# A change to a kernel

A Trainium2 kernel in raw Bass. Each change is traced through the code before it is run; then its result is given, and at the end why.

## The inputs

From the reference program:

~~~python
D_MODEL = 1024
BATCH = 1
SEQ = 256
DEPTH = 1
HEAD_DIM = 64
NSA_HEADS = 8
NSA_KV_HEADS = 2
NSA_GROUP = NSA_HEADS // NSA_KV_HEADS
SB_HEADS = 8
CMP_BLOCK = 32
CMP_STRIDE = 16
CMP_HIDDEN = HEAD_DIM
SEL_BLOCK = 64
SEL_TOPK = 16
WINDOW = 512
NSA_QBLOCK = 64
SB_QBLOCK = 128
N_BUCKETS = 32
MAX_DISTANCE = 128
D_FF = 4 * D_MODEL
EPS = 1e-6
FORCED_BONUS = 1e4
NEG_BLOCK = -1e9
NEG_LOGIT = -1e30
Q_A_W = NSA_HEADS * HEAD_DIM
KV_A_W = NSA_KV_HEADS * HEAD_DIM
GATE_A_W = NSA_HEADS * 3
SB_W = SB_HEADS * HEAD_DIM
IN_SPLITS = (Q_A_W, KV_A_W, KV_A_W, KV_A_W, KV_A_W, KV_A_W, KV_A_W, GATE_A_W, SB_W, SB_W, SB_W, D_MODEL, D_MODEL)
IN_WIDTH = Q_A_W + 6 * KV_A_W + GATE_A_W + 3 * SB_W + 2 * D_MODEL
MEM_LEN = 256
CHUNK = 128
SG_GROUPS = 8
SG_GROUP_DIM = 64
SG_WIDTH = SG_GROUPS * SG_GROUP_DIM
MLA_HEADS = 8
MLA_NOPE = 64
MLA_ROPE = 32
MLA_V = 64
MLA_QK = MLA_NOPE + MLA_ROPE
MLA_Q_RANK = 384
MLA_KV_RANK = 256
MLA_WIDTH = MLA_HEADS * MLA_V
MEM_HEADS = 4
COL_U = 0
def setup_inputs(seed=0):
    out = dict(first_inputs(seed))
    for name, value in second_inputs(seed + 1).items():
        if name != "x":
            out[name + "_2"] = value
    return out
def setup_inputs(seed=0):
    import zlib
    import numpy as np
    out = dict(_drawn_inputs(seed))
    spreads = {}
    factors = {'rel_bias': 3.27,
     'norm1_g': 8.0,
     'norm2_g': 5.325,
     'cmp_k_w1': 3.374,
     'cmp_k_w2': 3.211,
     'q_norm_g': 8.0,
     'k_norm_g': 8.0,
     'ffn1_norm_2': 2.901,
     'mix_norm_2': 2.846,
     'b_gate_2': 21.573,
     'sg_ln_g_2': 39.058,
     'sg_ln_b_2': 64.0,
     'mla_cq_norm_2': 8.0,
     'mla_ckv_norm_2': 8.0,
     'mla_q_norm_2': 8.0,
     'mla_k_norm_2': 8.0,
     'mem_norm_2': 8.0,
     'mem_q_norm_2': 8.0,
     'mem_k_norm_2': 8.0,
     'ffn2_norm_2': 10.623,
     'sg_b_2': 6.536}
    for name, (base, spread) in spreads.items():
        noise = np.random.default_rng([zlib.crc32(name.encode()), seed]).standard_normal(out[name].shape)
        drawn = base * np.exp(spread * noise) if base else spread * noise
        out[name] = __import__('jax').numpy.asarray(drawn.astype(out[name].dtype))
    for name, factor in factors.items():
        out[name] = (out[name] * factor).astype(out[name].dtype)
    return out
~~~

## The kernel

This version passes the check below. Parts that the changes do not touch are left out, as marked.

~~~python
from contextlib import ExitStack
import numpy as np
import concourse.bass as bass
from concourse import mybir
F32 = mybir.dt.float32
F32R = mybir.dt.float32r
I32 = mybir.dt.int32
ACT = mybir.ActivationFunctionType
ALU = mybir.AluOpType
AX = mybir.AxisListType
P = 128
T = 256
TT = T // P
D = 1024
KD = D // P
# ... lines 16 to 31 left out
SQ = 3
# ... lines 33 to 164 left out
MATRICES = ["ones", "ident", "halves", "neg_suffix", "neg_ones", "before", "not_before", "spread",
# ... lines 166 to 168 left out
def shape_constants():
# ... lines 170 to 173 left out
    m[MAT["ones"]] = 1
# ... lines 175 to 233 left out
def later_proj_names():
# ... lines 235 to 243 left out
    out += [f"cq{b}" for b in range(3)] + [f"ckv{b}" for b in range(2)] + ["kr"] + [f"qm{b}" for b in range(4)]
# ... lines 245 to 261 left out
def later_attn_names():
# ... lines 263 to 266 left out
    out += ["ss_cq", "ss_ckv"] + [f"ss_qm{b}" for b in range(3)] + ["sv0", "sv1", "ss_qm3"]
# ... lines 268 to 284 left out
def build(nc, stream, ada, c_d, x_t, mem_t, cols_d, mats_d, buckets_d, table_d, pos_d, cmp_w2_d,
# ... lines 286 to 288 left out
    with ExitStack() as ctx:
        def sb(name, shape, dt=F32):
            return ctx.enter_context(nc.sbuf_tensor(name, shape, dt))
        def sem(name):
            return ctx.enter_context(nc.semaphore(name))
# ... lines 294 to 300 left out
        def R(ap):
            return bass.AP(rounded_view[ap.tensor.name], ap.offset, ap.ap)
# ... lines 303 to 313 left out
        mod = sb("mod", [P, 48])
        mats = sb_split("mats", [P, len(MATRICES), P])
        ident_rounded = sb("ident_rounded", [P, P], F32R)
        cols = sb("cols", [P, N_COLS])
        half_bias = sb("half_bias", [P, 24])
        x = sb("x", [P, KD, T])
        u_both = sb_split("u", [P, 2 * KD, T])
        u, u_lo = u_both[:, 0::2, :], u_both[:, 1::2, :]
        body = sb_split("body", [P, 64, T])
        shared, wide = body[:, 0:32, :], body[:, 32:64, :]
        hidden, hidden_lo = body[:, 0::2, :], body[:, 1::2, :]
        raw, raw_lo = hidden[:, KF2:KF2 + KD, :], hidden_lo[:, KF2:KF2 + KD, :]
        pair_k = shared[:, 0:8, :]
        pair_q = shared[:, 8:16, :]
        bias = shared[:, 16:24, :]
        attn_a, attn_b = shared[:, 24:28, :], shared[:, 28:32, :]
        attn_c = bias[:, 0:4, :]
        k_squares = bias[:, 4:8, :]
        mem_hi, mem_lo = shared[:, 4:12, :], bias
        attn_a_lo1, attn_b_lo1 = pair_k[:, 0:4, :], pair_q[:, 4:8, :]
        attn_a_lo2, attn_c_lo2 = pair_q[:, 0:4, :], bias[:, 4:8, :]
        cmp_sb = attn_a[0:CMP_ROWS, 0, :].rearrange("p (w c) -> p w c", w=2)
        cmp_w2 = attn_a[:, 1, :].rearrange("p (w c) -> p w c", w=2)
        gates, merged = wide[:, 0:24, :], wide[:, 24:32, :]
# ... lines 338 to 343 stand in the diff
        part = sb("part", [P, 2, T])
        mem_k = sb("mem_k", [P, 4, T])
        mem_v = sb("mem_v", [P, TT, 512])
        qa = sb("qa", [P, 4, T])
        kcat = sb_split("kcat", [P, 2, 528])
        attn_b_lo2 = flat(kcat[:, :, :])[:, 0:1024].rearrange("p (b t) -> p b t", t=T)
        vcat = sb("vcat", [P, TT, 2, 2, P])
        cmp_exp = sb("cmp_exp", [P, 2, 16])
        cmp_turned = sb("cmp_turned", [P, 2, 16])
        cmp_k = sb("cmp_k", [P, 4, 16])
        pair_v = sb("pair_v", [P, TT, 8, P])
        bias_cmp = sb("bias_cmp", [P, 8, TT, N_CMP])
        lines = sb("lines", [P, 1024])
        buckets, bias_line, sg_b = lines[0:33, 0:512], lines[0:8, 512:1024], lines[0:1, :]
        vcmp = lines[:, 0:256].rearrange("p (s c) -> p s c", s=2)
        table = sb("table", [33, 8])
        gate_exp = sb("gate_exp", [P, TT, 24])
        gate_t = sb("gate_t", [P, 8, 6])
        sbw = flat(wide[:, 12:24, :]).rearrange("p (a b c) -> p a b c", a=2, b=4)
        logit = flat(wide[:, 24:32, :]).rearrange("p (a b) -> p a b", a=2)
        nsa_weights = [flat(wide[:, 28:32, :]), flat(wide[:, 24:28, :])]
        ada_flat = flat(ada_acc[:, :, :])
        latent_lo = wide[:, 24:29, :]
        latent = ada_flat[:, 0:1280].rearrange("p (b t) -> p b t", t=T)
# ... lines 368 to 383 left out
        spare += [flat(bias[:, 0:4, :]), flat(bias[:, 4:8, :]), flat(attn_b), flat(qa[:, :, :]), flat(mem_v[:, :, :])]
# ... lines 385 to 404 left out
        squares_ready, k_squares_ready = sem("squares_ready"), sem("k_squares_ready")
        raw_rounded, raw_ready = sem("raw_rounded"), sem("raw_ready")
        row_squares_ready, row_rinv_ready = sem("row_squares_ready"), sem("row_rinv_ready")
        row_gathering, row_gathered = sem("row_gathering"), sem("row_gathered")
        rinv_ready, normed = sem("rinv_ready"), sem("normed")
        u_normed, u_rounded, u_ready = sem("u_normed"), sem("u_rounded"), sem("u_ready")
        mod_ready, half_bias_ready = sem("mod_ready"), sem("half_bias_ready")
        gate_t_ready, tanh_ready = sem("gate_t_ready"), sem("tanh_ready")
        cmp_bounded, cmp_exp_ready, gate_exp_ready = sem("cmp_bounded"), sem("cmp_exp_ready"), sem("gate_exp_ready")
        cmp_rinv_ready, cmp_k_ready = sem("cmp_rinv_ready"), sem("cmp_k_ready")
        sb_log_ready, softplus_ready, sb_logits_ready = sem("sb_log_ready"), sem("softplus_ready"), sem("sb_logits_ready")
        logits_ready, weights_raw, weights_ready = sem("logits_ready"), sem("weights_raw"), sem("weights_ready")
        merged_raw, merged_rounded, merged_ready = sem("merged_raw"), sem("merged_rounded"), sem("merged_ready")
        silu_ready = sem("silu_ready")
        gate_scaled, half_copied = sem("gate_scaled"), sem("half_copied")
        def gated_before(before):
            return 0 if before == KF else KF2 - 1
        def halves_before(before):
            return KF - W1_WIDE + (0 if before == KF else 2 * KF2 - 2)
        mask_rounded = sem("mask_rounded")
        lines_cleared = sem("lines_cleared")
        hidden_raw, hidden_rounded, hidden_ready = sem("hidden_raw"), sem("hidden_rounded"), sem("hidden_ready")
        latent_ready, k_pe_ready = sem("latent_ready"), sem("k_pe_ready")
        rope_angle_ready, rope_ready = sem("rope_angle_ready"), sem("rope_ready")
        sg_var_ready, sg_dev_ready, sg_ln_ready = sem("sg_var_ready"), sem("sg_dev_ready"), sem("sg_ln_ready")
        sg_ready = sem("sg_ready")
# ... lines 431 to 436 stand in the diff
            b, k = where[name]
            eng.wait_ge(bank_full[b], k + 1)
        def evacuated(eng, name):
            b, k = where[name]
            eng.wait_ge(bank_free[b], k + 1)
        first_plain = [c[0] for c in stream_chunks()].index("cmp_k_w1") // SLOT
        split_slots = [n for n in range(n_slots) if not first_plain <= n < first_plain + 2 * CMP_CHUNKS // SLOT]
        nth_split = {n: q for q, n in enumerate(split_slots)}
        first_of_pool = nth_split[next(i for i, c in enumerate(stream_chunks()) if c[0] == "w_in" and c[2] == span(C_MB)) // SLOT]
        def by_pool(q):
            return False
        def splits_before(q, pool):
            return sum(by_pool(i) == pool for i in range(q))
        def gathered_blocks(row):
            return KD - 1
        slot_at = {"x_ss": 0, **{f"u{k}": 2 * k for k in range(KD)}}
        def ada_part(j):
            return slice(j * KD, (j + 1) * KD)
        def slot_weights(n):
            return ring[:, n % RING * SLOT * P:(n % RING + 1) * SLOT * P]
        def slot_round(q):
            return rounded[:, q % HALVES * SLOT * P:(q % HALVES + 1) * SLOT * P]
        def splitter(split):
# ... lines 460 to 465 left out
        def bank(name):
            return psum[where[name][0]]
        def free(ins, name):
            ins.then_inc(bank_free[where[name][0]], 1)
        def mat(name):
            return mats[:, MAT[name], :]
# ... lines 472 to 536 left out
        def _(pe):
            at = {"chunk": 0, "owed": 0, "squares": 0}
            def mm(out, lhs, rhs, start=False, stop=False):
                return nc.tensor.matmul(out, lhs, rhs, start=start, stop=stop, skip_group_check=True)
            def claim(name):
                b, k = where[name]
                if k:
                    pe.wait_ge(bank_free[b], k)
                return psum[b]
            def done(ins, name):
                ins.then_inc(bank_full[where[name][0]], 1)
                slot_at[name] = max(at["chunk"] - 1, 0) // SLOT
# ... lines 549 to 570 left out
            def project(name, k, rhs, ready=None):
                ps = claim(name)
# ... lines 573 to 581 left out
                done(ins, name)
            def project_wide(name, k, rhs, ready=None):
                ps = claim(name)
# ... lines 585 to 596 left out
                done(ins, name)
            def project_first(name, rhs, rounded, ready, before, halfway=None):
                ps = claim(name)
# ... lines 600 to 614 left out
                done(ins, name)
            def project_first_two(names, rhs, rounded, ready, before, halfway=None):
                hi, lo = rhs
                ps, weights, chunks = [claim(n) for n in names], [], []
# ... lines 619 to 641 left out
            def project_tokens(names, k, lhs, width, halfway=None, ready=None):
                ps = [claim(n) for n in names]
                hi, lo = lhs
                for i in range(k):
                    if halfway and i == k // 2:
                        halfway()
                    chunk = at["chunk"]
                    w_hi, w_lo = take(width // P)
                    if ready:
                        ready(i)
                    for t in range(TT):
                        at_t = slice(t * P, (t + 1) * P)
                        ins = mm(ps[t][:, 0:width], R(hi[:, i, at_t]), w_hi, i == 0)
                        if t == 0:
                            give_back(ins, chunk)
                        mm(ps[t][:, 0:width], R(hi[:, i, at_t]), w_lo)
                        ins = mm(ps[t][:, 0:width], R(lo[:, i, at_t]), w_hi, stop=i == k - 1)
                        if i == k - 1:
                            done(ins, names[t])
            def sum_squares(name, matrix, n=1):
                ps = claim("ss_" + name)
                for i in range(n):
                    q = at["squares"]
                    at["squares"] += 1
# ... lines 666 to 671 stand in the diff
                pe.wait_ge(latent_squares_summed, 1 if name == "cq" else 2)
                done(mm(ps[:, 0:T], mat("ones"), squares[:, (at["squares"] - n) % SQ, :], True, True), "ss_" + name)
            def sum_gathered(name, row):
                ps = claim(name)
                pe.wait_ge(row_gathered, row - ROW_1 + 1)
                n = gathered_blocks(row)
                mm(ps[:, 0:T], mat("ones"), row_squares[:, n - 1, :], True)
                for i in range(n, KD):
                    pe.wait_ge(row_squares_ready, row * KD + i + 1)
                    ins = mm(ps[:, 0:T], mat("ones"), row_squares[:, i, :], stop=i == KD - 1)
                done(ins, name)
            def sum_x_squares():
                ps = claim("x_ss")
                blocks = [*range(0, 2 * X_PAIRS, 2), *range(2 * X_PAIRS, KD)]
                for n, i in enumerate(blocks):
                    if n < X_PAIRS:
                        pe.wait_ge(x_pairs_summed, n + 1)
                    else:
                        pe.wait_ge(row_squares_ready, i + 1)
                    ins = mm(ps[:, 0:T], mat("ones"), merged[:, i, :], n == 0, n == len(blocks) - 1)
                done(ins, "x_ss")
            u_parts, hidden_parts, mem_parts = (u, u_lo), (hidden, hidden_lo), (mem_hi, mem_lo)
            def keep_warm(n):
                for _ in range(n):
                    mm(psum[WARM_BANK][:, 0:P], mat("ones"), mat("ones"), True, True)
            def spread_c():
                for n, h in enumerate(c_halves):
                    pe.wait_ge(c_silu_ready, n + 1)
                    done(mm(claim(f"c{n}")[:, 0:512], mat("ones"), c_rows[:, h], True, True), f"c{n}")
# ... lines 701 to 706 left out
            done(mm(claim("bias")[0:8, 0:512], table[:, :], buckets[:, :], True, True), "bias")
# ... lines 708 to 712 left out
            def first_tokens(names, k, w_hi, w_lo):
                for t, n in enumerate(names):
# ... lines 715 to 718 left out
                    if k == KD - 1 and len(names) > 1 and n.startswith("vsb"):
                        done(ins, n)
# ... lines 721 to 729 left out
            for n in FIRST_BANKS:
                if opens(n):
                    claim(n)
# ... lines 733 to 756 left out
            project("ga", KD, u_parts)
            project("ks", KD, u_parts)
            ps = claim("mem_ss")
            pe.wait_ge(mem_summed, 3)
            done(mm(ps[:, 0:T], mat("ones"), mem_squares[:, 0, :], True, True), "mem_ss")
            project("kw", KD, u_parts)
            pe.wait_ge(loaded["mats"], 16)
            sum_squares("ks", "halves")
            for b in range(4):
                project(f"qa{b}", KD, u_parts)
                sum_squares(f"qa{b - 1}" if b else "kw", "halves")
            pe.wait_ge(loaded["small"], 48)
            for w, n in enumerate("kv"):
                evacuated(pe, n + "c")
                if n == "v":
                    sum_squares("qa3", "halves")
                name = f"cmp_hid_{n}"
                ps = claim(name)
# ... lines 775 to 782 left out
                done(ins, name)
            def cmp_turn():
                for w, n in enumerate("kv"):
                    evacuated(pe, f"cmp_hid_{n}")
                    ps = claim(f"cmp_turn_{n}")
                    done(mm(ps[:, 0:2 * N_CMP], cmp_sb[:, w, :], mats[0:CMP_ROWS, MAT["spread"], 0:2 * N_CMP],
                            True, True), f"cmp_turn_{n}")
                evacuated(pe, "ga")
                ps = claim("ga_turn")
                for t in range(TT):
                    ins = mm(ps[:, t * 24:(t + 1) * 24], gate_raw[:, t * P:(t + 1) * P], mats[0:24, MAT["ident"], 0:24], t == 0, t == TT - 1)
                done(ins, "ga_turn")
            def cmp_out():
                evacuated(pe, "cmp_turn_k")
                ps = claim("cmp_out_k")
                done(mm(ps[:, 0:N_CMP], cmp_w2[:, 0, :], cmp_turned[:, 0, 0:N_CMP], True, True), "cmp_out_k")
                evacuated(pe, "cmp_turn_v")
                ps = claim("cmp_out_v")
                done(mm(ps[0:N_CMP, 0:P], cmp_turned[:, 1, 0:N_CMP], cmp_w2[:, 1, :], True, True), "cmp_out_v")
            def cmp_sum():
                evacuated(pe, "cmp_out_k")
                done(mm(claim("ss_cmp")[:, 0:N_CMP], mat("halves"), cmp_k[:, 1, 0:N_CMP], True, True), "ss_cmp")
            def sb_scores(b):
                evacuated(pe, f"kb{b}")
                evacuated(pe, f"qb{b}")
                heads = [(2 * b + s, own, claim(f"sbz{2 * b + s}")) for s, own in enumerate((LO, HI))]
                for h, own, ps in heads:
                    mm(ps[:, 0:T], pair_k[own, h, 0:P], pair_q[own, b, :], True)
                for h, own, ps in heads:
                    done(mm(ps[:, T:T + P], pair_k[own, h, P:T], pair_q[own, b, P:T], stop=True), f"sbz{h}")
            def sb_logits(h):
# ... lines 814 to 816 left out
                mm(ps[:, 0:T], mat("neg_suffix"), soft[:, 0:T])
                mm(ps[:, P:T], mat("neg_ones"), soft[:, T:T + P])
                mm(ps[:, T:T + P], mat("neg_suffix"), soft[:, T:T + P])
# ... lines 820 to 822 left out
                masks = R(mat("not_before")).unsqueeze(1).to_broadcast([P, 2, P])
                mm(diagonal, ident_rounded[:, :], masks, stop=True).then_inc(sb_logits_ready, 1)
            def pair_values(b, name, weights):
                ps = claim(name)
# ... lines 827 to 830 left out
                done(ins, name)
# ... lines 832 to 835 left out
            def nsa_scores(b):
# ... lines 837 to 840 left out
                for c in "ba":
                    for i, *_ in heads:
                        claim(f"nsa{i}{c}")
                for i, q0, q1, k in heads:
                    mm(bank(f"nsa{i}b")[:, 0:T], q1, both_tiles(k, 0), True)
                for i, q0, q1, k in heads:
                    done(mm(bank(f"nsa{i}b")[:, T:2 * T], q1, both_tiles(k, P), stop=True), f"nsa{i}b")
                for i, q0, q1, k in heads:
                    mm(bank(f"nsa{i}a")[:, 0:272], q0, k[:, 0:272], True)
                for i, q0, q1, k in heads:
                    done(mm(bank(f"nsa{i}a")[:, 272:288], q1, k[:, T:272], stop=True), f"nsa{i}a")
            def turn_block(ps, at_col, src):
                return nc.tensor.transpose(ps[:, at_col:at_col + P], src, mat("ident"))
            def nsa_turn(i):
                pe.wait_ge(weights_ready, i + 1)
                w = nsa_weights[i % 2]
                for t, c in enumerate("sw"):
                    turn_block(claim(f"nsat{i}{c}")[0:N_CMP], 384, w[:, 768 + 16 * t:768 + 16 * t + N_CMP])
                for br, c in enumerate("sw"):
# ... lines 860 to 863 left out
                    done(turn_block(ps, T, w[:, late + P:late + T]), f"nsat{i}{c}")
            def nsa_values(b):
                name = f"nsao{b}"
                ps = claim(name)
# ... lines 868 to 876 left out
                done(ins, name)
# ... lines 878 to 880 left out
            for h in range(8):
                project(f"ma{h}", KD, u_parts)
# ... lines 883 to 898 left out
            project("mb0", KD, u_parts)
            sb_values(3)
            def up_sb(m):
                project(f"up_sb{m}", 4, (attn_b, attn_b_lo1), (lambda i: evacuated(pe, f"sbo{i}")) if m == 0 else None)
            for i in range(8):
                if i:
                    project(f"mb{i}", KD, u_parts)
# ... lines 906 to 917 left out
            for m in range(KD):
# ... lines 919 to 921 left out
                if m - 1 in MEM_KEYS_AT:
                    sum_squares(f"mem_k{MEM_KEYS_AT[m - 1]}", "ones")
# ... lines 924 to 929 left out
            project_tokens(["mem_v0", "mem_v1"], KD, mem_parts, 512, lambda: sum_squares("mem_k3", "ones"))
            project_first_two(("w1_0", "w1_1"), u_parts, u_rounded, u_ready, ROW_1 * KD)
            for m in range(2, KF):
                (project_wide if m >= W1_WIDE else project)(f"w1_{m}", KD, u_parts)
            for m in range(KD):
                project_wide(f"w2_{m}", KF, hidden_parts, (lambda i: pe.wait_ge(hidden_ready, i + 1)) if m == 0 else None)
            def swiglu(p, row, before):
                project_first_two((f"{p}g0", f"{p}u0"), u_parts, u_rounded, u_ready, row * KD,
                                  lambda: sum_gathered(f"x{row - ROW_1 + 1}_ss", row))
                for m in range(1, KF2):
                    project_wide(f"{p}g{m}", KD, u_parts)
                    project_wide(f"{p}u{m}", KD, u_parts)
                for m in range(KD):
                    (project if row == ROW_4 and m == KD - 1 else project_wide)(
                        f"{p}d{m}", KF2, hidden_parts, (lambda i: pe.wait_ge(hidden_ready, before + i + 1)) if m == 0 else None)
            swiglu("f1", ROW_2, KF)
            raw_parts = (raw, raw_lo)
            project_first("cq0", raw_parts, raw_rounded, raw_ready, 0, lambda: sum_gathered("x3_ss", ROW_3))
            project("cq1", KD, raw_parts)
            project("cq2", KD, raw_parts)
            project_first("ckv0", u_parts, u_rounded, u_ready, ROW_3 * KD)
            project("ckv1", KD, u_parts)
            sum_added("cq", 3)
            project("kr", KD, u_parts)
# ... lines 954 to 968 stand in the diff
                    sum_squares(f"uq{h - 1}", "q_odd" if (h - 1) % 2 else "q_even")
            def sum_k_squares(b):
                for h in (2 * b, 2 * b + 1):
                    pe.wait_ge(k_squares_ready, h + 1)
                    done(mm(claim(f"ss_uk{h}")[:, 0:T], mat("ones"), k_squares[:, 2 * (h % 2) + b % 2, :], True, True),
                         f"ss_uk{h}")
            kv_latent = (latent[:, 3:5, :], latent_lo[:, 3:5, :])
            for b in range(RAW_GATES):
                project(f"uk{b}", 2, kv_latent, (lambda i: pe.wait_ge(latent_ready, 4 + i)) if b == 0 else None)
                if b == 0:
                    sum_squares("uq7", "q_odd")
                project(f"gate{b}", KD, u_parts)
                sum_k_squares(b)
            project_tokens(["uv0", "uv1"], 2, kv_latent, 512)
            for b in range(2):
                project(f"su{b}", KD, u_parts)
            def scores(i):
                if i < 8:
                    ps = claim(f"mla{i}")
                    mm(ps[:, 0:P], pair_q[:, i, 0:P], pair_k[:, i, 0:P], True)
                    done(mm(ps[:, P:384], pair_q[:, i, P:T], pair_k[:, i, :], stop=True), f"mla{i}")
                else:
                    h = i - 8
                    evacuated(pe, f"qm{h}")
                    evacuated(pe, f"mem_k{h}")
                    ps = claim(f"mem{h}")
                    mm(ps[:, 0:T], qa[:, h, 0:P], mem_k[:, h, :], True)
                    done(mm(ps[:, T:2 * T], qa[:, h, P:T], mem_k[:, h, :], stop=True), f"mem{h}")
            def turn(i):
                pe.wait_ge(weights_ready, 8 + i + 1)
                w = logit[:, 1 - i % 2, :]
                if i < 8:
                    ps = claim(f"mlat{i}")
                    for j in range(3):
                        ins = turn_block(ps, j * P, w[:, j * P:(j + 1) * P])
                    done(ins, f"mlat{i}")
                else:
                    ps = claim(f"memt{i - 8}")
# ... lines 1007 to 1010 left out
                    done(ins, f"memt{i - 8}")
# ... lines 1012 to 1015 left out
            def memory_values(h):
                w = turned[:, h % 2, 0, :]
                evacuated(pe, f"memt{h}")
                ps = claim(f"memo{h}")
                mm(ps[:, 0:T], mem_v[:, 0, h * P:(h + 1) * P], w[:, 0:T], True)
                done(mm(ps[:, 0:T], mem_v[:, 1, h * P:(h + 1) * P], w[:, T:2 * T], stop=True), f"memo{h}")
# ... lines 1022 to 1025 left out
            for b in range(2, 4):
                project(f"su{b}", KD, u_parts)
            def spatial(b, c):
                name = f"sg{b}{c}"
                ps = claim(name)
                mm(ps[:, 0:T], sg_v[:, c, b * P:(b + 1) * P], sg_w[:, 2 * b:2 * b + 2, :], True)
                done(mm(ps[:, 0:T], mat("ones"), lines[:, b * T:(b + 1) * T], stop=True), name)
            for i in range(12):
                if i < 10:
                    project(f"gate{2 * i + RAW_GATES}", KD, u_parts)
                    project(f"gate{2 * i + RAW_GATES + 1}", KD, u_parts)
# ... lines 1037 to 1040 left out
                else:
                    for m in range(KD):
# ... lines 1043 to 1048 left out
                        project(f"br_b{m}", 4, (attn_b, attn_b_lo2), (lambda i: evacuated(pe, f"mlao{i}")) if m == 0 else None)
# ... lines 1050 to 1070 left out
            for m in (0, 2, 4, 5):
                claim(f"mix2_{m}")
# ... lines 1073 to 1090 left out
        def _(pool):
# ... lines 1092 to 1098 left out
            def split_slot(q):
                pool.wait_ge(slot_rounded, q + 1)
                w = slot_weights(split_slots[q])
                pool.tensor_tensor(R(w), w, R(slot_round(q)), ALU.subtract).then_inc(slot_split_by_pool, 1)
# ... lines 1103 to 1162 left out
            gather_squares(ROW_1, "mix", lambda i: load_ada(ADA_MIX + i - 1, ADA_MIX + i))
            split_slots_until("mem_v1")
            load_ada(ADA_MIX + gathered_blocks(ROW_1) - 1, 48 - ADA_EARLY)
            pool.wait_ge(ada_summed, 48)
            pool.dma_start(sg_w[:, :, :], sg_w_d).then_inc(loaded["sg"], 16)
            pool.dma_start(sg_ln[:, :, :], sg_ln_d).then_inc(loaded["sg"], 16)
            pool.memset(lines[:, :], 0.0).then_inc(lines_cleared, 1)
            pool.wait_ge(lines_cleared, 1)
            pool.dma_start(sg_b, sg_b_d).then_inc(loaded["sg"], 16)
            pool.wait_ge(loaded["sg"], 48)
            pool.affine_select(out=sg_w[:, :, :], in_=sg_w[:, :, :], compare_op=ALU.is_ge, fill=0.0, base=0,
                               pattern=[[0, 8], [1, P]], channel_multiplier=-1).then_inc(sg_w_ready, 1)
            def add_latent_squares(first, n):
                q = first % SQ
                for i in range(1, n):
                    pool.wait_ge(squares_ready, first + i + 1)
                    if i > 1:
                        pool.wait_ge(latent_squares_adding, i - 1)
                    ins = pool.tensor_tensor(squares[:, q, :], squares[:, q, :], squares[:, (first + i) % SQ, :], ALU.add)
                    if i < n - 1:
                        ins.then_inc(latent_squares_adding, 1)
                ins.then_inc(latent_squares_summed, 1)
            for row, last in ((ROW_2, "w2_"), (ROW_3, "f1d"), (ROW_4, "mix2_")):
                gather_squares(row, last)
# ... lines 1187 to 1192 stand in the diff
            n_squares, n_rinv, n_row = [0], [0], [0]
            step = chain(act, act_step)
            a = nc.scalar.activation
            def round_slot(q, n):
                act.wait_ge(slot_full[n % RING], 16 * (n // RING + 1))
                if q >= HALVES:
                    act.wait_ge(slot_used, split_slots[q - HALVES] + 1)
                a(R(slot_round(q)), slot_weights(n), ACT.Copy).then_inc(slot_rounded, 1)
            ahead = splitter(round_slot)
            def output(name, reach=HALVES):
                ahead(name, reach)
                full(act, name)
            def taken(name):
                ahead(name)
                evacuated(act, name)
            def square(name):
                n = n_squares[0]
# ... lines 1210 to 1215 stand in the diff
                output("ss_" + name)
                free(a(log_ms[:, :], bank("ss_" + name)[:, 0:T], ACT.Ln, scale=1.0 / width, bias=col("eps")), "ss_" + name)
                taken("ss_" + name)
                if last_reader:
                    last_reader()
                a(rinv[:, n % 2, :], log_ms[:, :], ACT.Exp, scale=-0.5).then_inc(rinv_ready, 1)
                act.wait_ge(rinv_ready, n + 1)
            def row_square(dst, src, ready=None):
                for i in range(KD):
                    if ready:
                        ready(i)
                    a(dst[:, i, :], src[:, i, :], ACT.Square).then_inc(row_squares_ready, 1)
            def row_inv(name, reach=HALVES):
                n_row[0] += 1
                output(name, reach)
                free(a(log_ms[:, :], bank(name)[:, 0:T], ACT.Ln, scale=1.0 / D, bias=col("eps")), name)
                evacuated(act, name)
                a(row_rinv[:, :], log_ms[:, :], ACT.Exp, scale=-0.5).then_inc(row_rinv_ready, 1)
                act.wait_ge(row_rinv_ready, n_row[0])
            def round_row(row, hi, lo):
                for i in range(KD):
                    act.wait_ge(u_normed, (row - (row > ROW_2)) * KD + i + 1)
                    a(R(hi[:, i, :]), lo[:, i, :], ACT.Copy).then_inc(u_rounded, 1)
# ... lines 1239 to 1245 left out
            def copy(dst, name, src=None, reach=HALVES, **kw):
                output(name, reach)
                free(a(dst, bank(name)[:, 0:T] if src is None else src, ACT.Copy, **kw), name)
            def spread_heads(dst, name):
# ... lines 1250 to 1252 left out
                a(dst[:, :, 0, 0:HD], src[:, :, 0, :], ACT.Copy)
                free(a(dst[:, :, 1, HD:P], src[:, :, 1, :], ACT.Copy), name)
# ... lines 1255 to 1263 left out
            for k in range(KD):
# ... lines 1265 to 1269 left out
                if k == 0:
                    full(act, "bias")
                    free(a(bias_line, bank("bias")[0:8, :], ACT.Copy, scale=HD ** 0.5), "bias")
            for i in range(KD):
                act.wait_ge(loaded["mem" if i < KD // 2 else "mem_end"], 16)
                a(mem_squares[:, i, :], mem_n[:, i, :], ACT.Square).then_inc(row_squares_ready, 1)
# ... lines 1276 to 1278 left out
            for t in range(TT):
                src = bank(f"vsw{t}")[:, t * T:(t + 1) * T].rearrange("p (r s d) -> p r s d", r=2, d=HD)
                a(vcat[:, t, :, 0, 0:HD], src[:, :, 0, :], ACT.Copy)
                free(a(vcat[:, t, :, 1, HD:P], src[:, :, 1, :], ACT.Copy), f"vsw{t}")
            for t in range(TT):
                spread_heads(pair_v[:, t, :, :], f"vsb{t}")
            for w, n in enumerate(("kc", "vc")):
                output(n)
                for h, own in enumerate((LO, HI)):
                    for e, rr in enumerate((LO, HI)):
                        ins = a(kc_ext[rr, w, h, 0:T - e], bank(n)[own, w * T + e:(w + 1) * T], ACT.Copy)
                free(ins, n)
            def key_blocks(first):
                for b in (first, first + 1):
                    output(f"kb{b}")
                    ps = bank(f"kb{b}")[:, b % 2 * T:(b % 2 + 1) * T]
                    a(pair_k[LO, 2 * b, :], ps[LO, :], ACT.Copy)
                    free(a(pair_k[HI, 2 * b + 1, :], ps[HI, :], ACT.Copy), f"kb{b}")
            copy(gate_raw, "ga", bank("ga")[0:24, 0:T])
            key_blocks(0)
            square("ks")
            row_inv("mem_ss")
            square("kw")
            key_blocks(2)
            inv_rms("ks", HD, None)
            for b in range(4):
                square(f"qa{b}")
# ... lines 1306 to 1309 left out
            a(ident_rounded[:, :], mat("ident"), ACT.Copy).then_inc(mask_rounded, 1)
            a(R(mat("not_before")), mat("not_before"), ACT.Copy).then_inc(mask_rounded, 1)
# ... lines 1312 to 1340 left out
            for h in range(8):
# ... lines 1342 to 1352 left out
                if h == 1:
                    output("cmp_out_k")
                    a(cmp_k[:, 0, 0:N_CMP], bank("cmp_out_k")[:, 0:N_CMP], ACT.Copy)
                    free(a(cmp_k[:, 1, 0:N_CMP], bank("cmp_out_k")[:, 0:N_CMP], ACT.Square), "cmp_out_k")
# ... lines 1357 to 1359 left out
                    a(vcmp[0:N_CMP, 0, 0:HD], ps[0:N_CMP, 0:HD], ACT.Copy)
                    free(a(vcmp[0:N_CMP, 1, HD:P], ps[0:N_CMP, HD:P], ACT.Copy), "cmp_out_v")
# ... lines 1362 to 1371 left out
            for i in range(8):
# ... lines 1373 to 1376 left out
                for br, c in enumerate("sw"):
                    output(f"nsat{i}{c}")
                    ps = bank(f"nsat{i}{c}")
                    a(turned[:, i % 2, br, 0:384], ps[:, 0:384], ACT.Copy)
                    free(a(turned_c[0:N_CMP, i % 2, br, :], ps[0:N_CMP, 384:512], ACT.Copy), f"nsat{i}{c}")
# ... lines 1382 to 1384 left out
            def round_merged(before, lo, first=None, then=None):
                for m in range(KD):
# ... lines 1387 to 1393 left out
                    a(R(merged[:, m, :]), lo[:, m, :], ACT.Copy).then_inc(merged_rounded, 1)
# ... lines 1395 to 1398 left out
            def round_hidden(i):
                a(R(hidden[:, i, :]), hidden_lo[:, i, :], ACT.Copy).then_inc(hidden_rounded, 1)
            def memory_key_square(m):
                if m in MEM_KEYS_AT:
                    square(f"mem_k{MEM_KEYS_AT[m]}")
# ... lines 1404 to 1410 left out
            square("mem_k3")
# ... lines 1412 to 1417 left out
            def copy_half(dst, name):
                output(name)
                a(dst, bank(name)[:, T:2 * T], ACT.Copy).then_inc(half_copied, 1)
# ... lines 1421 to 1433 left out
            def round_and_square(last, i, gain):
                taken(f"{last}{i}")
                a(R(u[:, i, :]), x[:, i, :], ACT.Copy, scale=col(gain, i)).then_inc(u_rounded, 1)
                a(row_squares[:, i, :], x[:, i, :], ACT.Square).then_inc(row_squares_ready, 1)
# ... lines 1438 to 1448 left out
                        if m >= 2:
                            act.wait_ge(hidden_raw, before + m - 1)
                        copy_half(part[:, m % 2, :], f"{p}g{m}")
                        act.wait_ge(hidden_raw, before + m)
                        round_hidden(m - 1)
                        ahead(f"{p}u{m}")
                        act.wait_ge(gate_scaled, gated_before(before) + m)
                    a(part[:, m % 2, :], part[:, m % 2, :], ACT.Silu).then_inc(silu_ready, 1)
                    if m:
                        copy_half(hidden_lo[:, m, :], f"{p}u{m}")
                    else:
                        ahead(f"{p}u0")
                ahead(f"{p}u{KF2 - 1}")
                act.wait_ge(hidden_raw, before + KF2)
                round_hidden(KF2 - 1)
            swiglu("f1", KF)
            def round_raw(i):
                ahead(f"f1d{i}", HALVES + 1 if i < KD - 1 else HALVES)
                evacuated(act, f"f1d{i}")
                a(R(raw[:, i, :]), x[:, i, :], ACT.Copy, scale=col("mix_norm_2", i)).then_inc(raw_rounded, 1)
            for i in range(4):
                round_raw(i)
            ahead("f1d4")
# ... lines 1472 to 1477 stand in the diff
            def latent_block(i, name, gain, k):
                square(name)
                free(a(latent[:, i, :], bank(name)[:, 0:T], ACT.Copy, scale=col(gain, k)), name)
            for b in range(3):
                n_squares[0] += 1
                taken(f"cq{b}")
                a(squares[:, (n_squares[0] - 1) % SQ, :], latent[:, b, :], ACT.Square).then_inc(squares_ready, 1)
            inv_rms("cq", 384, lambda: taken("mem_k2"))
            latent_block(3, "ckv0", "mla_ckv_norm_2", 0)
            latent_block(4, "ckv1", "mla_ckv_norm_2", 1)
            output("kr")
            ps = bank("kr")
            for s in range(2):
                a(k_squares[HI, s, :], ps[HI, 0:T], ACT.Square, scale=0.5 ** 0.5)
# ... lines 1492 to 1503 stand in the diff
                copy(sg_v[:, t, :], f"sv{t}", bank(f"sv{t}")[:, :])
            square("uq0")
            for h in range(1, 8):
                square(f"uq{h}")
                inv_rms(f"uq{h - 1}", 96, lambda: taken(f"qm{h + 1}") if h < 3 else act.wait_ge(normed, h - 2))
            def k_square(b):
                output(f"uk{b}")
                ps = bank(f"uk{b}")
                a(k_squares[LO, b % 2, :], ps[LO, 0:T], ACT.Square).then_inc(k_squares_ready, 1)
                a(k_squares[HI, 2 + b % 2, :], ps[HI, 0:T], ACT.Square).then_inc(k_squares_ready, 1)
            k_square(0)
            inv_rms("uq7", 96, lambda: act.wait_ge(normed, 6))
            for b in range(RAW_GATES):
                copy(gates[:, b, :], f"gate{b}")
                for h in (2 * b, 2 * b + 1):
                    inv_rms(f"uk{h}", 96, lambda: act.wait_ge(normed, 7 + h))
                if b < RAW_GATES - 1:
                    k_square(b + 1)
            for t in range(TT):
                spread_heads(pair_v[:, t, :, :], f"uv{t}")
            nc.scalar.preload_act_table_set("gelu_and_others")
            for t in range(TT):
                evacuated(act, f"sv{t}")
# ... lines 1527 to 1535 left out
            def attend(i):
# ... lines 1537 to 1539 left out
                else:
# ... lines 1541 to 1548 left out
                    free(a(stats[:, i % 2, 3, 5:6], stats[:, i % 2, 1, 1:2], ACT.Copy), f"mem{i - 8}")
# ... lines 1550 to 1569 left out
            def round_mixed(i):
                evacuated(act, f"mix2_{i}")
                a(R(u[:, i, :]), x[:, i, :], ACT.Copy, scale=col("ffn2_norm_2", i)).then_inc(u_rounded, 1)
            def square_mixed(i):
                a(row_squares[:, i, :], x[:, i, :], ACT.Square).then_inc(row_squares_ready, 1)
# ... lines 1575 to 1586 left out
        def _(dve):
# ... lines 1588 to 1590 left out
            def split_slot(q, n):
# ... lines 1592 to 1595 left out
                v.tensor_tensor(R(w), w, R(slot_round(q)), ALU.subtract).then_inc(slot_split, 1)
# ... lines 1597 to 1603 left out
            def split_output(hi, lo, name):
                output(name)
                step(v.tensor_copy(R(hi), bank(name)[:, 0:T]))
                free(v.tensor_tensor(R(lo), bank(name)[:, 0:T], R(hi), ALU.subtract), name)
# ... lines 1608 to 1619 left out
            def norm_row(hi, lo, src, gain, row, shift=None, meanwhile=None):
# ... lines 1621 to 1626 left out
                for i in range(KD):
                    dve.wait_ge(u_rounded, row * KD + i + 1)
                    if shift is None:
                        ins = v.tensor_tensor(R(lo[:, i, :]), lo[:, i, :], R(hi[:, i, :]), ALU.subtract)
                    else:
                        ins = v.scalar_tensor_tensor(out=R(lo[:, i, :]), in0=lo[:, i, :], scalar=shift[:, i:i + 1],
                                                     in1=R(hi[:, i, :]), op0=ALU.add, op1=ALU.subtract)
# ... lines 1634 to 1652 left out
            v.memset(mat("ones"), 1.0).then_inc(ones_ready, 1)
# ... lines 1654 to 1676 left out
            def low_part_of_u(i):
                dve.wait_ge(u_rounded, ROW_X * KD + i + 1)
                v.scalar_tensor_tensor(out=R(u_lo[:, i, :]), in0=u_lo[:, i, :], scalar=mod[:, i:i + 1], in1=R(u[:, i, :]),
                                       op0=ALU.add, op1=ALU.subtract).then_inc(u_ready, 1)
# ... lines 1681 to 1721 left out
            before = mat("before")
# ... lines 1723 to 1734 left out
            for h in range(8):
# ... lines 1736 to 1771 left out
                if h and h % 2 == 0:
                    split_output(attn_b[:, h // 2 - 1, :], attn_b_lo1[:, h // 2 - 1, :], f"sbo{h // 2 - 1}")
# ... lines 1774 to 1814 left out
            split_output(attn_b[:, 3, :], attn_b_lo1[:, 3, :], "sbo3")
# ... lines 1816 to 1828 left out
            def rest_of_merged(n, m, lo):
                dve.wait_ge(merged_rounded, n + 1)
                v.tensor_tensor(R(lo[:, m, :]), lo[:, m, :], R(merged[:, m, :]), ALU.subtract).then_inc(merged_ready, 1)
            def rest_of_hidden(n, i):
                dve.wait_ge(hidden_rounded, n + 1)
                v.tensor_tensor(R(hidden_lo[:, i, :]), hidden_lo[:, i, :], R(hidden[:, i, :]), ALU.subtract).then_inc(hidden_ready, 1)
# ... lines 1835 to 1920 left out
            def add_and_split(last, gate, gain, row):
                def low_part(i):
                    dve.wait_ge(u_rounded, row * KD + i + 1)
                    v.scalar_tensor_tensor(out=R(u_lo[:, i, :]), in0=x[:, i, :], scalar=gain[:, i:i + 1], in1=R(u[:, i, :]),
                                           op0=ALU.mult, op1=ALU.subtract).then_inc(u_ready, 1)
# ... lines 1926 to 1958 left out
            def raw_low_part(i):
                dve.wait_ge(raw_rounded, i + 1)
                v.scalar_tensor_tensor(out=R(raw_lo[:, i, :]), in0=x[:, i, :], scalar=gains("mix_norm_2")[:, i:i + 1],
                                       in1=R(raw[:, i, :]), op0=ALU.mult, op1=ALU.subtract).then_inc(raw_ready, 1)
# ... lines 1963 to 2004 left out
            for first, n, last, sums, meanwhile in ((0, 3, "cq2", "ss_cq", "ckv1"), (3, 2, "ckv1", "ss_ckv", "qm0")):
# ... lines 2006 to 2008 left out
                for i in range(first, first + n):
# ... lines 2010 to 2018 left out
                    v.tensor_tensor(R(lo), lo, R(z), ALU.subtract).then_inc(latent_ready, 1)
            for b in range(4):
                normalise(f"qm{b}", [qa[:, b, :]], "mem_q_norm_2")
# ... lines 2022 to 2029 left out
            def mla_q_gain(h):
                dve.wait_ge(squares_ready, 19 + h + 1)
# ... lines 2032 to 2041 left out
            ahead("sv1", HALVES - 1)
# ... lines 2043 to 2062 left out
            def sg_norm():
# ... lines 2064 to 2066 left out
                for t in range(TT):
                    ahead("su3", HALVES + 2 * t)
                    s = sg_v[:, t, :]
                    step(v.tensor_scalar(s, s, sg_stat[:, t, 6:7], sg_stat[:, t, 9:10], ALU.subtract, ALU.mult))
                    step(v.tensor_tensor(s, s, sg_ln[:, 0, :], ALU.mult))
                    v.tensor_tensor(s, s, sg_ln[:, 1, :], ALU.add).then_inc(sg_ln_ready, 1)
            def logits(i):
# ... lines 2074 to 2076 left out
                if i < 8:
# ... lines 2078 to 2081 left out
                    v.scalar_tensor_tensor(out=w[:, 0:P], in0=ps[:, 0:P], scalar=scale, in1=mat("not_after"), op0=ALU.mult, op1=ALU.add)
                    v.tensor_scalar(w[:, P:T], ps[:, P:T], scale, None, ALU.mult)
                    free(v.scalar_tensor_tensor(out=w[:, T:384], in0=ps[:, T:384], scalar=scale, in1=mat("not_after"),
# ... lines 2085 to 2114 left out
            def spatial_output(b, c):
# ... lines 2116 to 2123 left out
                if c == TT - 1:
                    taken(name)
                    step(v.tensor_copy(R(attn_a[:, b, :]), attn_a_lo2[:, b, :]))
                    v.tensor_tensor(R(attn_a_lo2[:, b, :]), attn_a_lo2[:, b, :], R(attn_a[:, b, :]), ALU.subtract).then_inc(sg_ready, 1)
# ... lines 2128 to 2130 left out
            for i in range(12):
# ... lines 2132 to 2148 left out
                if i and i % 2 == 0 and i <= 8:
                    split_output(attn_b[:, i // 2 - 1, :], attn_b_lo2[:, i // 2 - 1, :], f"mlao{i // 2 - 1}")
# ... lines 2151 to 2172 left out
def lay_out(a):
# ... lines 2174 to 2209 left out
    table = np.concatenate([a["rel_bias"], np.ones((1, 8), np.float32)])
# ... lines 2211 to 2232 left out
~~~

## The check

Each version is built for the chip and then run in the instruction-level simulator with its race detector on. The run must end, and the outputs must be finite and agree with the reference within bounds. A version can fail by a data race, a semaphore race, a deadlock, NaN or inf, wrong values, a read of memory that it has not written, or a refusal by the build. The simulator fills memory that was never written with NaN and refuses most reads of bytes that still belong to an earlier tile. The race detector takes semaphore waits and drains, with what follows from them, as order. Queue order serves between TensorE's matmuls and transposes, except in the row-tile case below; on another engine it does not order a compute instruction's write after an earlier compute instruction's read, whatever the distance. It also counts as data races, when nothing orders them, two engines on one PSUM bank and 32-partition quadrant, reads included; two matmuls from different row tiles of one tiling mode into one bank and quadrant; and two Pool instructions in which different Q7 cores both read or both write the same 16 partitions, the cores being counted from each operand's start partition. A wait on an engine's compute instruction covers its earlier compute instructions. Most reads of SBUF or PSUM bytes last written under another tensor's name are refused, padding included.

## Change 1, to the kernel above

~~~diff
--- before.py
+++ after.py
@@ -338,6 +338,8 @@
         merged_lo1, merged_lo2 = wide[:, 16:24, :], pair_k
         mem_n, mem_squares, mem_n_lo = wide[:, 0:8, :], wide[:, 8:16, :], wide[:, 24:32, :]
         squares = sb("squares", [P, SQ, T])
+        qm_hi, qm_lo = attn_b[:, 0:2, :], attn_b[:, 2:4, :]
+        ones_rounded = ident_rounded
         log_ms = sb("log_ms", [P, T])
         rinv = sb("rinv", [P, 2, T])
         row_rinv = sb("row_rinv", [P, T])
@@ -431,6 +433,7 @@
         branches_added = sem("branches_added")
         gelu_ready, raw_gate_ready = sem("gelu_ready"), sem("raw_gate_ready")
         ones_ready = sem("ones_ready")
+        qm_hi_ready, qm_lo_ready, unit_ready = sem("qm_hi_ready"), sem("qm_lo_ready"), sem("unit_ready")
         latent_squares_adding, latent_squares_summed = sem("latent_squares_adding"), sem("latent_squares_summed")
         act_step, dve_step = sem("act_step"), sem("dve_step")
         def full(eng, name):
@@ -666,6 +669,15 @@
                     pe.wait_ge(squares_ready, q + 1)
                     ins = mm(ps[:, 0:T], mat(matrix), squares[:, q % SQ, :], i == 0, i == n - 1)
                 done(ins, "ss_" + name)
+            def sum_split(i):
+                ps = claim(f"ss_qm{i}")
+                at["squares"] += 1
+                if i == 0:
+                    pe.wait_ge(unit_ready, 1)
+                pe.wait_ge(qm_hi_ready, i + 1)
+                mm(ps[:, 0:T], ones_rounded[:, :], R(qm_hi[:, i % 2, :]), True)
+                pe.wait_ge(qm_lo_ready, i + 1)
+                done(mm(ps[:, 0:T], ones_rounded[:, :], R(qm_lo[:, i % 2, :]), stop=True), f"ss_qm{i}")
             def sum_added(name, n):
                 ps = claim("ss_" + name)
                 at["squares"] += n
@@ -954,15 +966,15 @@
             project("qm0", KD, u_parts)
             sum_added("ckv", 2)
             project("qm1", KD, u_parts)
-            sum_squares("qm0", "ones")
+            sum_split(0)
             project("qm2", KD, u_parts)
-            sum_squares("qm1", "ones")
+            sum_split(1)
             project("qm3", KD, u_parts)
-            sum_squares("qm2", "ones")
+            sum_split(2)
             evacuated(pe, "kr")
             pe.wait_ge(loaded["late_mats"], 16)
             done(mm(claim("kr_rot")[:, 0:T], mat("rotate"), kr[:, 0, :], True, True), "kr_rot")
-            project_tokens(["sv0", "sv1"], KD, u_parts, 512, lambda: sum_squares("qm3", "ones"))
+            project_tokens(["sv0", "sv1"], KD, u_parts, 512, lambda: sum_split(3))
             for h in range(8):
                 project(f"uq{h}", 3, (latent, latent_lo), (lambda i: pe.wait_ge(latent_ready, i + 1)) if h == 0 else None)
                 if h:
@@ -1187,6 +1199,11 @@
                 if row == ROW_3:
                     add_latent_squares(10, 3)
                     add_latent_squares(13, 2)
+                    for i in range(4):
+                        pool.wait_ge(squares_ready, 15 + i + 1)
+                        pool.wait_ge(qm_hi_ready, i + 1)
+                        pool.tensor_tensor(R(qm_lo[:, i % 2, :]), squares[:, (15 + i) % SQ, :], qm_hi[:, i % 2, :],
+                                           ALU.subtract).then_inc(qm_lo_ready, 1)
             split_slots_until("f2d7")
         @block.scalar
         def _(act):
@@ -1210,6 +1227,9 @@
                 n_squares[0] += 1
                 output(name)
                 a(squares[:, n % SQ, :], bank(name)[:, 0:T], ACT.Square).then_inc(squares_ready, 1)
+            def square_split(i):
+                square(f"qm{i}")
+                a(R(qm_hi[:, i % 2, :]), bank(f"qm{i}")[:, 0:T], ACT.Square).then_inc(qm_hi_ready, 1)
             def inv_rms(name, width, last_reader):
                 n = n_rinv[0]
                 n_rinv[0] += 1
@@ -1472,6 +1492,7 @@
             act.wait_ge(rope_angle_ready, 1)
             a(rope[:, :, :], rope[:, :, :], ACT.Sin).then_inc(rope_ready, 1)
             nc.scalar.preload_act_table_set("natural_log_exp_and_others")
+            a(ones_rounded[:, :], mat("ones"), ACT.Copy).then_inc(unit_ready, 1)
             row_square(row_squares, x, lambda i: round_raw(i) if i >= 4 else None)
             row_inv("x3_ss")
             round_row(ROW_3, u, u_lo)
@@ -1492,12 +1513,12 @@
                 a(k_squares[LO, 2 + s, :], ps[LO, 0:T], ACT.Square, scale=0.5 ** 0.5)
             free(a(kr[:, 0, :], ps[:, 0:T], ACT.Copy, scale=col("mla_k_rope")), "kr")
             inv_rms("ckv", 256, lambda: taken("mem_k3"))
-            square("qm0")
-            square("qm1")
+            square_split(0)
+            square_split(1)
             inv_rms("qm0", P, lambda: act.wait_ge(latent_ready, 3))
-            square("qm2")
+            square_split(2)
             inv_rms("qm1", P, lambda: act.wait_ge(latent_ready, 5))
-            square("qm3")
+            square_split(3)
             inv_rms("qm2", P, lambda: taken("qm0"))
             inv_rms("qm3", P, lambda: taken("qm1"))
             for t in range(TT):
~~~

### Trace

1. Hunks, in order.
- Buffers: `qm_hi = attn_b[:, 0:2, :]`, `qm_lo = attn_b[:, 2:4, :]`. `attn_b` is `shared[:, 28:32, :]`, so these are blocks 28-29 and 30-31 of `body`. `ones_rounded` is a second name for `ident_rounded`, F32R [128,128].
- Three semaphores: `qm_hi_ready`, `qm_lo_ready`, `unit_ready`.
- PE: `sum_split(i)` does two F32R matmuls into `ss_qm{i}` and replaces `sum_squares("qm{i}", "ones")` at four places.
- Pool: four subtracts after `add_latent_squares(13, 2)`, reading `squares` and `qm_hi`, writing `R(qm_lo)`.
- ACT: `square_split` adds a second Square of bank `qm{i}` into `R(qm_hi)`. One copy fills `ones_rounded`. Four calls are changed.

2. Square numbering. Pool's calls name 10, 11, 12 for cq and 13, 14 for ckv, so qm0..qm3 are 15..18, and `mla_q_gain` waits `19 + h + 1` for uq. Pool's `15 + i + 1` gives 16, 17, 18, 19, each matching. PE keeps the count with `at["squares"] += 1`, so uq0 still finds q=19. The numbers agree.

3. Reuse of `squares` (SQ=3). The slots are qm0→0, qm1→1, qm2→2, qm3→0. Can ACT overwrite slot 0 for qm3 while Pool still reads qm0 there? Before `square_split(3)`, ACT has passed `inv_rms("qm0")`, whose `output("ss_qm0")` waits for PE's `done`. PE issues that matmul only after `pe.wait_ge(qm_lo_ready, 1)`, which Pool's subtract increments on completion. The read is over. For uq0, slot 1 was last read for qm1, and ss_qm1 was awaited. uq1 takes slot 2, and `inv_rms("qm2")` comes earlier. Slots 0, 1 and 2 for qm0-qm2 follow `inv_rms("ckv")`, which waits for the Pool sums and PE's reading of them. Closed.

4. Reuse of the two-deep `qm_hi` and `qm_lo`. At i=2, ACT writes `qm_hi[:,0]` after `inv_rms("qm0")`: both PE matmuls and Pool's read for i=0 precede ss_qm0 full. At i=3 it writes `qm_hi[:,1]` after `inv_rms("qm1")`. Pool writes `qm_lo[:,0]` at i=2 only once `squares_ready` reaches 18, and ACT's increment to 18 comes after that same wait on PE. i=3 is alike with 19. These write-after-read pairs are ordered through semaphores.

5. PSUM. The second Square reads bank `qm{i}` after `squares_ready` has risen. Could DVE touch that bank meanwhile? The body of `normalise` is left out. Its scale is `rinv`, and ACT increments `rinv_ready` for qm0 after the second Square in its own stream; a wait on an engine's compute instruction covers its earlier compute instructions. The printed lines show no earlier DVE reader. ACT's two reads are on one engine. `ss_qm{i}` is claimed before its start=True matmul, and one group is open in it. No conflict is visible.

6. Deadlock? For i=0: PE completes qm0, sums ckv, completes qm1, then waits for hi 1. ACT passes `inv_rms("ckv")` (ss_ckv is already issued) and does `square_split(0)`. Pool has finished its latent adds, takes 16 and hi 1, and raises lo 1. PE goes on. For i=1: ACT needs qm1 full, which PE issued before `sum_split(0)`. For i=3: `sum_split(3)` sits halfway through sv0/sv1, after qm3; ACT reaches `square_split(3)` after `inv_rms("qm1")`, whose sum was issued before qm3. `square` calls `output` once, so the weight-slot rounding runs at its former points. No cycle.

7. `ones_rounded`. ACT overwrites the identity after swiglu f1. The printed PE reader is in `sb_logits`, far earlier, and ACT has since waited for many later PE outputs such as f1d. It reads `mat("ones")`, written under the plain name by `v.memset`. `unit_ready` reaches 1 before `sum_split(0)` reads. The tensor is written and read as `ident_rounded`. Other readers in left-out lines cannot be judged.

8. `attn_b` bytes. The previous contents are f1's hidden blocks 14-15 (hi and lo), last read by f1d matmuls that PE issued before qm0; `output("qm0")` orders ACT behind them. Later use is `split_output(attn_b...)` for mlao0, long after. `spare` includes `flat(attn_b)`, but Pool waits `ada_summed, 48` before any of this. Left-out lines 1963-2062 are not judged.

9. Names and dtypes of the new operands. `R(ap)` builds an access on `rounded_view[ap.tensor.name]`, another handle over the same bytes.
- ACT writes `R(qm_hi[:, i % 2, :])`: under body's rounded view.
- PE reads `R(qm_hi)`: same view.
- Pool writes `R(qm_lo)`, PE reads `R(qm_lo)`: same view.
- `squares` is written and read plain.
- Pool's second input is `qm_hi[:, i % 2, :]` with no `R`: it reads under the name `body` what was last written under the rounded one.

Is that cross-name read used anywhere in passing code? `split_output` writes `R(hi)` and subtracts `R(hi)`. `rest_of_merged`, `rest_of_hidden`, `raw_low_part`, `low_part`, the latent subtract, `spatial_output` and the slot split all read the rounded half through `R`; their plain inputs (`lo`, `w`, `x`) were written plain. The check refuses most reads of bytes last written under another tensor's name. At i=0, after `wait_ge(qm_hi_ready, 1)`, the 256 columns of body block 28 were last written by ACT through the view, and no plain write intervenes. The refusal then falls on Pool's first subtract, on every schedule. The lines building `rounded_view` are left out (294-300), so the view's name is inferred from the lookup.

10. Remaining: engine legality. Pool touches only SBUF; ACT reads PSUM and writes SBUF. The F32R pair in each matmul matches, and 256 columns fit one bank. Values: hi + lo restores the fp32 square to well within bounds. Nothing fails here.

11. Weighing. Ordering, slot reuse and progress close through `qm_lo_ready`, ss_qm and `squares_ready`. The remaining fault is Pool's plain-name read of `qm_hi`, certain if the rounded view bears its own name. The forecast is a refused read at the first Pool subtract; a pass stays possible if the view counts as the same tensor.

Verdict before the run: it reads memory that it has not written, or goes out of bounds (chance of passing: 30 in 100).

### Result

The version read memory that it had not written, or went out of bounds.

~~~text
RuntimeError: Attempt to read data for sbuf tensor body (id: 22) accessed memory that's potentially conflicting with
  - body_rounded_54 (line 299, 
~~~

## Trying a fix

Step 9 found it. The message's `body_rounded_54` is the view under which ACT last wrote `R(qm_hi[:, i % 2, :])`, and `body` is the name Pool's unwrapped `qm_hi[:, i % 2, :]` reads; the message is cut after line 299. The second input needs `R`; no other printed operand of the change mixes the names.

~~~diff
--- before.py
+++ after.py
@@ -1203,5 +1203,5 @@
                         pool.wait_ge(squares_ready, 15 + i + 1)
                         pool.wait_ge(qm_hi_ready, i + 1)
-                        pool.tensor_tensor(R(qm_lo[:, i % 2, :]), squares[:, (15 + i) % SQ, :], qm_hi[:, i % 2, :],
+                        pool.tensor_tensor(R(qm_lo[:, i % 2, :]), squares[:, (15 + i) % SQ, :], R(qm_hi[:, i % 2, :]),
                                            ALU.subtract).then_inc(qm_lo_ready, 1)
             split_slots_until("f2d7")
~~~

Pool then reads block 28 or 29 under the name ACT wrote, as `split_slot` does on Pool with two rounded operands. Bytes, waits and counts stay as traced in steps 2 to 6. The risk is a second fault hidden by the refusal: a left-out reader of `ident_rounded` or user of `attn_b`, or an early DVE access to bank `qm{i}` beside the second Square. None shows in printed lines. Chance of passing: 76 in 100.

The patched version passed the check.

The pass confirms that the unwrapped operand was what the check refused, and that no second fault lay behind it in the simulator. The patched version was not run on a chip. The comparison with Pool's `split_slot` is one of form only: its one rounded input is `R(slot_round(q))`, the other rounded operand is its output, and `by_pool` returns False, so by the printed lines no slot is given to Pool. `R` keeps the offset and access pattern, so the patch only quiets the check: the program reads the same bytes after the same waits as before. No overlap and no part of the change is given up.

## Why change 1 failed

The rule is the check's own: most reads of bytes last written under another tensor's name are refused, and Pool's subtract is one of them. Before the change, these squares stayed in `squares`, written and read plain, and the printed splits read the rounded half through `R`.

By the code only the checker objects: the view is used throughout as the same bytes, and `pool.wait_ge(qm_hi_ready, i + 1)` already orders the read after the write.

The trace in hindsight. The forecast was right. Step 9 decided it, and it holds: it compared the new operands' names at writer and reader and found Pool's `qm_hi` the only mismatch. It inferred the view's own name, because the lines that build `rounded_view` are left out; the message settles that. Steps 5, 7 and 8 left `normalise`, other readers of the identity and other users of `attn_b` open. The patched version's pass shows no fault there that the check sees, and none in the slot reuse and waits of steps 3, 4 and 6. The trace named no second fault.

To carry over. When a change adds a reader of bytes that were written under another handle, such as a rounded view, compare the tensor name at the write and at each read, operand by operand; a correct semaphore wait does not satisfy the name rule.
